# A change to a kernel

A Trainium2 kernel in raw Bass. Each change is traced through the code before it is run; then its result is given, and at the end why.

## The inputs

From the reference program:

~~~python
D_MODEL = 1024
BATCH = 1
SEQ = 512
DEPTH = 2
GRID_W = 64
Q_BLOCK = 128
ROPE_THETA = 10000.0
EPS = 1e-6
GQA_HEADS = 8
GQA_KV_HEADS = 2
GQA_GROUP = GQA_HEADS // GQA_KV_HEADS
GQA_HEAD_DIM = 64
GQA_WIDTH = GQA_HEADS * GQA_HEAD_DIM
GQA_KV_WIDTH = GQA_KV_HEADS * GQA_HEAD_DIM
MLA_HEADS = 8
MLA_Q_RANK = 256
MLA_KV_RANK = 128
MLA_NOPE_DIM = 64
MLA_ROPE_DIM = 32
MLA_V_DIM = 64
MLA_QK_DIM = MLA_NOPE_DIM + MLA_ROPE_DIM
MLA_WIDTH = MLA_HEADS * MLA_V_DIM
MIX_WIDTH = GQA_WIDTH + MLA_WIDTH
IN_SIZES = (GQA_WIDTH, GQA_KV_WIDTH, GQA_KV_WIDTH, MLA_Q_RANK, MLA_KV_RANK + MLA_ROPE_DIM)
IN_WIDTH = sum(IN_SIZES)
IN_OFFSETS = tuple(int(v) for v in np.cumsum(IN_SIZES)[:-1])
MEM_TOKENS = 256
MEM_HEADS = 4
MEM_HEAD_DIM = 128
MEM_WIDTH = MEM_HEADS * MEM_HEAD_DIM
N_EXPERTS = 16
EXPERT_FF = 512
EC_CAPACITY_FACTOR = 2
CHUNK = 64
D_MIX = D_MODEL
A_WIDTH = D_MIX // 4
A_HEADS = 4
A_HEAD_DIM = A_WIDTH // A_HEADS
A_BLOCK = 128
POOL_WINDOWS = (2, 4, 8, 16)
def setup_inputs(seed=0):
    out = dict(first_inputs(seed))
    for name, value in second_inputs(seed + 1).items():
        if name != "x":
            out[name + "_2"] = value
    return out
def setup_inputs(seed=0):
    import zlib
    import numpy as np
    out = dict(_drawn_inputs(seed))
    spreads = {}
    factors = {'ln_mem': 7.04, 'ln_mem_kv': 4.555, 'a_vnorm_g_2': 4.468, 'conv_b_2': 2.714}
    for name, (base, spread) in spreads.items():
        noise = np.random.default_rng([zlib.crc32(name.encode()), seed]).standard_normal(out[name].shape)
        drawn = base * np.exp(spread * noise) if base else spread * noise
        out[name] = __import__('jax').numpy.asarray(drawn.astype(out[name].dtype))
    for name, factor in factors.items():
        out[name] = (out[name] * factor).astype(out[name].dtype)
    return out
~~~

## The kernel

This version passes the check below. Parts that the changes do not touch are left out, as marked.

~~~python
from contextlib import ExitStack
import concourse.bass as bass
from concourse import mybir
F32 = mybir.dt.float32
F32R = mybir.dt.float32r
ALU = mybir.AluOpType
ACT = mybir.ActivationFunctionType
AX = mybir.AxisListType
EPS = 1e-6
KB = 1024
NT = 4
D = 1024
# ... lines 13 to 20 stand in the diff
V2 = dict(norm1=(0, 8), a_vnorm=(8, 2), b_scale=(10, 2), c_norm=(12, 4), norm2=(16, 8),
          conv_w=(24, 132), conv_b=(156, 44))
NV2 = 200
# ... lines 24 to 28 left out
OX, OH, OA, OST, OWH, OWL, OT, OC = (k * KB for k in (0, 16, 48, 136, 160, 172, 184, 196))
# ... lines 30 to 32 left out
    def mark(self, *keys):
        self.n += self.step
        for k in keys:
            self.val[k] = self.n
        return self.sem, self.step
    def point(self, *key):
        self.val[key] = self.n
    def at(self, *key):
        assert not self.strict or key in self.val, key
        return self.sem, self.val.get(key, 0)
# ... lines 43 to 47 left out
    def wait_ge(self, sem, value):
        if self.seen.get(id(sem), 0) < value:
            self.eng.wait_ge(sem, value)
            self.seen[id(sem)] = value
class Dry:
# ... lines 53 to 56 left out
    memset = dma_start = indirect_dma_start = wait_ge = then_inc = same
# ... lines 58 to 60 left out
class Order:
# ... lines 62 to 71 left out
    def do(self, *step):
        self.steps.append(step)
    def take(self):
        b = min((b for b in self.banks if not b["held"]), key=lambda b: b["since"])
        b["held"] = True
        b["n"] += 1
        return b["i"], b["n"] - 1
    def drop(self, u):
        b = self.banks[u[0]]
        assert b["held"] and b["n"] - 1 == u[1]
        self.turn += 1
        b["held"], b["since"] = False, self.turn
# ... lines 84 to 90 left out
    def load(self, after=None):
# ... lines 92 to 130 left out
    def tm(self, src, K, ntile, out, before={}):
# ... lines 132 to 149 left out
    def om(self, src, K, h, out, before={}):
# ... lines 151 to 369 left out
    def memory(self, l):
# ... lines 371 to 382 left out
        def vout(m, u, i):
            self.do("mem_v", l, m, u, i)
# ... lines 385 to 391 stand in the diff
            self.do("mem_q", l, j, u, i)
            self.drop(u)
# ... lines 394 to 437 left out
        def last():
            turn_p(6)
            values(2)
# ... lines 441 to 453 stand in the diff
        self.eload, self.ecur = NS, 0
        def used(i):
            if self.eload < n:
                self.do("eload", l, self.eload, ("chunk", i))
                self.eload += 1
            elif 3 <= i % NS < 3 + NSTAGE:
                self.limit = NCH
                self.load(("echunk", l, i))
        i, u = self.fm(("moe", l), None)
        assert self.split == self.cur == self.limit
        self.do("point", "router", l)
# ... lines 465 to 471 stand in the diff
        u = self.take()
        self.do("lg_turn", l, u)
# ... lines 474 to 486 left out
        xtok(1)
        u = self.take()
# ... lines 489 to 496 stand in the diff
        self.drop(u2)
# ... lines 498 to 527 stand in the diff
                    self.do("expert1", l, j, kc, o, u, a)
                    used(a)
                    used(a + 1)
            self.do("act", l, j, G, U)
            self.drop(G)
            self.drop(U)
        def tact(j):
# ... lines 535 to 553 stand in the diff
                self.do("scatter", l, j, f, u)
                self.do("add", ("e", l, j), f, u, ("scatter", l, j, f))
                self.drop(u)
                if j == 7:
                    self.prep(3 * l + 3, f)
        choose(0)
        turn_x(0)
        for j in range(8):
# ... lines 562 to 579 stand in the diff
    def mixer2(self, l):
        s = ("mix2", l)
# ... lines 582 to 785 left out
def f(ap):
    return ap.bitcast(F32)
class Layout:
    def __init__(self, nc, ps, dram):
        self.ps, self.dram = ps, dram
        n = [0]
        def at(name, off, shape, dt=F32):
            n[0] += 1
            return nc.alloc_sbuf_tensor_at(f"{name}_{n[0]}", shape, dt, offset=B0 + off)
        def A(name, off, shape, dt=F32):
            return at(name, OA + off, shape, dt)
        def T(name, off, shape, dt=F32):
            return at(name, OT + off, shape, dt)
# ... lines 799 to 809 left out
        self.st = at("st", oc, [128, 256])
# ... lines 811 to 820 left out
        self.nsq = [T("nsq0", 0, [128, 512]), T("nsq1", 2 * KB, [128, 512])]
        self.nrow = T("nrow", 8 * KB, [128, 512])
        self.nacc = T("nacc", 10 * KB, [128, 512])
        Rx, Rm = A("Rx", 52 * KB, [128, 512]), T("Rm", 4 * KB, [128, 512])
# ... lines 825 to 827 left out
        self.xt = at("xt", OH, [128, NT, D])
        c0 = self.c0
        self.ident = c0[:, C_ID:C_ID + 128]
# ... lines 831 to 833 left out
        self.iota = c0[:, C_IOTA:C_IOTA + 64]
        self.mhalf = c0[:, C_MH:C_MH + 16]
        self.stage = [at(f"stage{i}", OST + 4 * KB * i, [128, 1024]) for i in range(NSTAGE)]
        self.whi = [at(f"whi{i}", OWH + 4 * KB * i, [128, 1024], F32R) for i in range(NW)]
# ... lines 838 to 854 left out
        self.tmp = [T(f"tmp{i}", 2 * KB * i, [128, 512]) for i in range(6)]
        self.y1h = A("y1h", 8 * KB, [128, 4, 512], F32R)
        self.y1l = A("y1l", 0, [128, 4, 512], F32R)
        self.mq = at("mq", OH, [128, 8, 512])
        self.mk = at("mk", OH + 16 * KB, [128, 8, 512])
        Pr = [A(f"Pr{i}", (32, 42)[i] * KB, [128, 512]) for i in range(2)] + self.tmp[2:4]
        PT = [A(f"PT{i}", (60, 68, 34, 52)[i] * KB, [128, 4, 512]) for i in range(4)]
        self.mx = A("mx", 32 * KB, [128, 2, D])
        self.mj = A("mj", 40 * KB, [128, 2, D])
# ... lines 864 to 868 left out
        self.kT = A("kT", 24 * KB, [128, 4, 256])
        self.mV = A("V", 28 * KB, [128, 2, 512])
# ... lines 871 to 895 stand in the diff
        self.mask = T("mask", 5 * KB, [128, 4, 16])
        self.aff = T("aff", 10 * KB, [128, 4, 16])
        self.posT = T("posT", 10 * KB + 256, [128, 4, 16])
        self.lg = T("lg", 10 * KB + 512, [128, 4, 16])
        self.affr = T("affr", 10 * KB + 768, [128, 4, 8, 8], F32R)
        self.m8 = T("m8", 11 * KB + 768, [16, 8])
        self.lgT = T("lgT", 6 * KB, [16, 512])
# ... lines 903 to 919 left out
        self.xb = [T(f"xb{i}", 2112 * i, [128, 528]) for i in range(2)]
        self.t2 = [T(f"t2{i}", 4224 + 2 * KB * i, [128, 512]) for i in range(3)]
# ... lines 922 to 926 left out
        self.t3 = [T(f"t3{i}", 2 * KB * i, [128, 512]) for i in range(6)]
        self.fg = T("fg", 0, [128, D])
# ... lines 929 to 948 left out
    def expert(self, l, i):
        wg, wu, wd = self.dram["wg"], self.dram["wu"], self.dram["wd"]
# ... lines 951 to 957 left out
        if r < 16:
            kc, s, e = r // 4, r // 2 % 2, r % 2
# ... lines 960 to 980 left out
def vec1(M, l, n, k=0):
    c = l * NV1 + V1[n][0] + k
    return M.vecs[:, c:c + 1]
def vec2(M, l, n, k=0):
# ... lines 985 to 991 left out
def pe_program(eng, S, M, steps):
# ... lines 993 to 1008 left out
    for name, *a in steps:
# ... lines 1010 to 1269 left out
        elif name == "lg_turn":
# ... lines 1271 to 1273 left out
            for m in range(NT):
                t = pe.transpose(o[:, m * 16:(m + 1) * 16], M.lgT[:, m * 128:(m + 1) * 128], M.ident[0:16, 0:16])
            t.then_inc(*S.pe.mark(("lg_turn", l)))
        elif name == "softmax1":
# ... lines 1278 to 1280 left out
            for m in range(NT):
                t = pe.transpose(o[0:16, m * 128:(m + 1) * 128], M.aff[:, m, :], M.ident)
            t.then_inc(*S.pe.mark(("aff_turn", l)))
        elif name == "topk":
# ... lines 1285 to 1287 left out
            for m in range(NT):
                t = pe.transpose(o[:, m * 16:(m + 1) * 16], M.work[:, m * 128:(m + 1) * 128], M.ident[0:16, 0:16])
            t.then_inc(*S.pe.mark(("work_turn", l)))
        elif name == "count":
# ... lines 1292 to 1301 left out
            t.then_inc(*S.pe.mark(("count", l)))
# ... lines 1303 to 1311 left out
        elif name == "xt":
            m, half, u = a
            o = claim(u)
            for i in range(4):
                q.wait_ge(*S.dve.at("x", 9, 4 * half + i))
                t = pe.transpose(o[:, i * 128:(i + 1) * 128], M.x[:, 4 * half + i, m * 128:(m + 1) * 128], M.ident)
            t.then_inc(*S.pe.mark(("xt", m, half)))
        elif name == "gate":
            l, j, u = a
            o = claim(u)
# ... lines 1322 to 1337 stand in the diff
            if kc == 0:
                claim(u)
            w = []
            for e in range(2):
                q.wait_ge(*S.slot[(c + e) % NS].at("e", l, c + e))
                w.append(M.slots[l][(c + e) % NS])
            q.wait_ge(*S.act.at("xin", l, j, kc // 2))
            for kk in range(2):
# ... lines 1346 to 1352 stand in the diff
            l, j, u = a
            o = claim(u)
            q.wait_ge(*S.dve.at("hact", l, j))
            for i in range(4):
                t = pe.transpose(o[:, i * 128:(i + 1) * 128], M.hact[:, i * 128:(i + 1) * 128], M.ident)
            t.then_inc(*S.pe.mark(("tact", l, j)))
        elif name == "expert2":
            l, j, k, hs, Y, c = a
            w = []
            for e in range(2):
                q.wait_ge(*S.slot[(c + e) % NS].at("e", l, c + e))
                w.append(M.slots[l][(c + e) % NS])
            q.wait_ge(*S.act.at("eT", l, j))
            for h in hs:
                if k == 0:
                    claim(Y[h])
                for e in range(2):
                    r = slice(64 * e, 64 * e + 64)
                    t = pe.matmul(M.ps[Y[h][0]][r, :], M.eT[:, k, r], w[e][:, h * 512:(h + 1) * 512],
                                  start=k == 0, stop=k == 3)
            t.then_inc(*S.pe.mark(("e", l, c), ("e", l, c + 1), ("down", l, j), *(("down", l, j, h) for h in hs)))
        elif name == "scatter":
            l, j, i, u = a
            o = claim(u)[:, :]
            q.wait_ge(*S.dve.at("selT", l, j))
# ... lines 1378 to 1385 stand in the diff
            o = claim(u)
            q.wait_ge(*S.act.at("g_sq", l))
# ... lines 1388 to 1391 left out
        elif name == "g_rows":
            l, m, u = a
            o = claim(u)
            for j in range(2):
                q.wait_ge(*S.act.at("gelu_v", l, j))
                t = pe.transpose(o[:, j * 128:(j + 1) * 128], M.v[:, j, m * 128:(m + 1) * 128], M.ident)
# ... lines 1398 to 1422 left out
        elif name == "intra":
            l, h, j, u = a
            p, r = h // 2, slice(64 * (h % 2), 64 * (h % 2) + 64)
# ... lines 1426 to 1456 left out
def act_program(eng, S, M, steps):
    q, ac = Queue(eng), eng
    def copy(o, i, *keys, f=ACT.Copy, **kw):
        return ac.activation(o, i, f, **kw).then_inc(*S.act.mark(*keys))
    for name, *a in steps:
        if name == "point":
            S.act.point("point", *a)
        elif name == "start":
            ac.dma_start(M.c0[:, :], M.dram["c0"]).then_inc(*S.c0.mark(("c0",)))
            ac.dma_start(M.vecs[:, :], M.dram["vecs"]).then_inc(*S.vec.mark(("vec",)))
# ... lines 1467 to 1481 left out
        elif name == "whi":
            i, = a
            q.wait_ge(*S.stage[i % NSTAGE].at("load", i))
# ... lines 1485 to 1491 stand in the diff
            N = ntile * 128
            q.wait_ge(*S.pe.at("point", "attended", l))
# ... lines 1494 to 1529 left out
        elif name == "heads":
# ... lines 1531 to 1533 left out
            for g in range(2):
                r, o = slice(64 * g, 64 * g + 64), slice(64 - 64 * g, 128 - 64 * g)
# ... lines 1536 to 1656 left out
            q.wait_ge(*S.dve.at("lg", l))
            copy(M.lg[:, :, :], M.lg[:, :, :], ("exp", l), f=ACT.Exp)
# ... lines 1659 to 1664 stand in the diff
            copy(o, x, ("xtok", l, m, half), ("free",) + u)
# ... lines 1666 to 1674 stand in the diff
            q.wait_ge(*S.pe.at("gu", l, j, 0))
            if j:
                q.wait_ge(*S.dve.at("hact", l, j - 1))
            q.wait_ge(*S.dve.at("gate", l, j))
            copy(M.th[:, :], M.ps[G[0]][:, :], ("th", l, j), f=ACT.Tanh, scale=M.st[:, 168 + j:169 + j])
        elif name == "tact":
            l, j, u = a
            q.wait_ge(*S.pe.at("tact", l, j))
            if j:
                q.wait_ge(*S.pe.at("down", l, j - 1))
            copy(M.eT[:, :, :], M.ps[u[0]][:, :].rearrange("p (a s) -> p a s", a=4), ("eT", l, j), ("free",) + u)
        elif name == "yout":
# ... lines 1687 to 1695 stand in the diff
            q.wait_ge(*S.dve.at("rs", i))
            all_before(q, S, "mixer2", l)
# ... lines 1698 to 1781 left out
def pool_program(eng, S, M, steps):
    q, gp = Queue(eng), eng
# ... lines 1784 to 1786 left out
    def power(o, n, *keys):
        after_own()
        gp.tensor_tensor(o, o, M.mhalf[:, 0:n], ALU.pow).then_inc(*S.pool.mark(*keys))
    def row_scale(ns, m):
# ... lines 1791 to 1794 left out
        gp.tensor_scalar(o, M.st[:, m:m + 1], EPS, M.st[:, 4 + m:5 + m], ALU.add, ALU.add).then_inc(*S.pool.mark())
# ... lines 1796 to 1798 left out
    for name, *a in steps:
# ... lines 1800 to 1803 left out
        elif name == "prep":
# ... lines 1805 to 1811 left out
            gp.tensor_tensor(M.nacc[:, :], (M.nsq[0] if k == 1 else M.nacc)[:, :], M.nsq[k % 2][:, :], ALU.add).then_inc(
# ... lines 1813 to 1830 left out
        elif name == "head_rot":
# ... lines 1832 to 1837 left out
            gp.tensor_tensor(r, r, M.cosg[:, :], ALU.mult).then_inc(*S.pool.mark(("head_cos", l, tile)))
        elif name == "mk":
            l, p, u, i = a
            for h in (2 * p, 2 * p + 1):
# ... lines 1842 to 1845 left out
                gp.tensor_copy(M.mk[64:128, h, :], M.krope[64:128, :]).then_inc(*S.pool.mark(("mk", l, h)))
        elif name == "y":
            l, g, j, u = a
            if g == 0:
                q.wait_ge(*S.act.at("hi", ("y", l), j))
                after_own()
                gp.tensor_tensor(M.ygl[:, j, :], M.tmp[j % 2][:, :], f(M.ygh[:, j, :]), ALU.subtract).then_inc(
                    *S.pool.mark(("lo", ("y", l), j)))
        elif name == "mem_rows":
            l, = a
            for m in range(2):
# ... lines 1857 to 1859 left out
                gp.tensor_scalar(c, c, EPS, None, ALU.add).then_inc(*S.pool.mark())
                power(c, 1, ("mem_scale", l, m))
        elif name == "softmax0":
# ... lines 1863 to 1865 left out
            gp.memset(M.ones[:, :], 1.0).then_inc(*S.pool.mark(("ones", l)))
        elif name == "fetch":
            l, j = a
# ... lines 1869 to 1879 stand in the diff
            for t in M.xb + M.ps2:
                after_own()
                gp.memset(t[:, 0:16], 0.0).then_inc(*S.pool.mark(("edges", l)))
# ... lines 1883 to 1885 left out
            gp.memset(M.sg[64:128, :, 0:64], 0.0).then_inc(*S.pool.mark(("sg_zero", l)))
# ... lines 1887 to 1894 left out
def sp_program(eng, S, M, steps):
    q, sp = Queue(eng), eng
    for name, *a in steps:
        if name == "start":
            for m in range(NT):
                sp.dma_start(M.xn[:, m, :], M.dram["x"][m * 128:(m + 1) * 128, :]).then_inc(*S.x_in[m].mark(("x_in",)))
        elif name == "load":
            i, after = a
# ... lines 1903 to 1905 left out
            if after:
                q.wait_ge(*S.pe.at("e", *after[1:]))
            sp.dma_start(M.stage[i % NSTAGE][:, :], M.dram["wpk"][i]).then_inc(*S.stage[i % NSTAGE].mark(("load", i)))
        elif name == "start2":
            for i, t in enumerate((M.cosg, M.sing, M.mcs)):
                sp.dma_start(t[:, :], M.dram["rope1"][i]).then_inc(*S.rope.mark(("rope", 0)))
            sp.dma_start(M.lng[:, :], M.dram["fing"][0, 0:1, :].rearrange("a (k p) -> p (a k)", p=128),
                         allow_slow_non_contiguous=True).then_inc(
                *S.fing.mark(("fing", 0)))
        elif name == "mem_load":
            l, = a
            all_before(q, S, "attended", l)
            for m in range(2):
                sp.dma_start(M.mx[:, m, :], M.dram["mem"][m * 128:(m + 1) * 128, :]).then_inc(
                    *S.mem_in[m].mark(("mem", l)))
        elif name == "early":
            l, = a
            all_before(q, S, "memory", l)
            for i in (0, 1, 2, 9, 10, 11, 12):
# ... lines 1925 to 1932 stand in the diff
            elif after[0] == "chunk":
                q.wait_ge(*S.pe.at("e", l, after[1]))
            elif after[0] == "router":
                q.wait_ge(*S.pe.at("point", "router", l))
            elif after[0] == "turned":
# ... lines 1938 to 1940 left out
            sp.dma_start(M.slots[l][i % NS][:, :], M.expert(l, i)).then_inc(*S.slot[i % NS].mark(("e", l, i)))
        elif name == "xstore":
            l, m = a
            for h in range(2):
                q.wait_ge(*S.act.at("xtok", l, m, h))
# ... lines 1946 to 1952 stand in the diff
            l, = a
            all_before(q, S, "mixer2", l)
            s = M.dram["sgu"]
# ... lines 1956 to 1961 left out
            sp.dma_start(M.icnt[:, :, :], M.dram["pool"][:, 0:1024].rearrange("p (h t) -> p h t", h=2)).then_inc(
                *S.pool_in[0].mark(("pool", l)))
            sp.dma_start(M.B64[:, :], M.dram["pool"][:, 1024:1152]).then_inc(*S.pool_in[1].mark(("pool", l)))
            sp.dma_start(M.dt[:, :, :], M.dram["dtab"]).then_inc(*S.dtab.mark(("dtab", l)))
        elif name == "fg_load":
            q.wait_ge(*S.act.at("hi", ("inner", 1), 21))
            q.wait_ge(*S.dve.at("lo", ("inner", 1), 21))
            sp.dma_start(M.fg[:, :], M.dram["fing"][1]).then_inc(*S.fing.mark(("fing", 1)))
        elif name == "final":
            m, = a
            q.wait_ge(*S.dve.at("final", m))
            sp.dma_start(M.dram["out"][m * 128:(m + 1) * 128, :], M.xn[:, m, :]).then_inc(*S.out[m].mark(("out",)))
# ... lines 1974 to 1976 left out
def dve_program(eng, S, M, steps):
    q, ve = Queue(eng), eng
    def tt(o, a, b, op, *keys):
        ve.tensor_tensor(o, a, b, op).then_inc(*S.dve.mark(*keys))
    def stt(o, a, s, b, op0, op1, *keys):
        ve.scalar_tensor_tensor(out=o, in0=a, scalar=s, in1=b, op0=op0, op1=op1).then_inc(*S.dve.mark(*keys))
    def ts(o, a, s1, op0, *keys, s2=None, op1=None):
        if op1 is None:
            ve.tensor_scalar(o, a, s1, None, op0).then_inc(*S.dve.mark(*keys))
        else:
            ve.tensor_scalar(o, a, s1, s2, op0, op1).then_inc(*S.dve.mark(*keys))
    def after_own():
        q.wait_ge(S.dve.sem, S.dve.n)
    def share(kind, l, n):
# ... lines 1991 to 1993 left out
        ts(P, P, M.st[:, c + 3:c + 4], ALU.mult, ("share", kind, l, n))
# ... lines 1995 to 1998 left out
    def mshare(l, d):
# ... lines 2000 to 2003 left out
        for i in range(2):
            P = M.Pr["mem"][d % 2][:, i, :]
            ts(P, P, M.st[:, c + 6 + i:c + 7 + i], ALU.mult, ("mshare", l, d))
    q.wait_ge(*S.c0.at("c0"))
    q.wait_ge(*S.vec.at("vec"))
    for name, *a in steps:
# ... lines 2010 to 2015 left out
        elif name == "low":
# ... lines 2017 to 2021 left out
            stt(lo, M.x[:, k, :], gain(M, *src, k), f(hi), ALU.mult, ALU.subtract, ("lo", src, k))
# ... lines 2023 to 2028 left out
        elif name == "nstat":
            ns, u = a
            q.wait_ge(*S.pe.at("nstat", ns))
            ts(M.st[:, 0:4], M.ps[u[0]][:, 0:4], 1.0 / 1024, ALU.mult, ("nstat", ns), ("free",) + u, s2=EPS, op1=ALU.add)
        elif name == "nstat6":
# ... lines 2034 to 2036 left out
            ts(M.st[:, 0:4], two[:, :, 0], 1.0 / 1024, ALU.mult, ("nstat6", 0), s2=EPS, op1=ALU.add)
# ... lines 2038 to 2042 left out
            ts(M.st[:, 4:8], M.st[:, 4:8], 1.0 / 1024, ALU.mult, ("nstat6", 1), s2=EPS, op1=ALU.add)
            q.wait_ge(*S.pool.at("npow6", 1))
            tt(M.st[:, 8:12], M.st[:, 0:4], M.st[:, 4:8], ALU.mult, ("rows6",))
        elif name == "nrows":
# ... lines 2047 to 2051 left out
            for part, c in ((0, 8), (1, 0)) if ns == 6 else ((0, 0),):
                r = M.nacc if part else M.nrow
                ve.tensor_copy(r[:, :].rearrange("p (a f) -> p a f", a=NT),
                               M.st[:, c:c + NT].unsqueeze(2).to_broadcast([128, NT, 128])).then_inc(
# ... lines 2056 to 2062 left out
        elif name == "wlo":
            i, = a
            q.wait_ge(*S.whi.at("w", i))
            q.wait_ge(*S.stage[i % NSTAGE].at("load", i))
# ... lines 2067 to 2073 stand in the diff
            (s, l), us, ntile, k0 = a
            N = ntile * 128
            for k, u in enumerate(us, k0):
                hi, lo = M.acts[s, l][k]
                q.wait_ge(*S.act.at("hi", (s, l), k))
                stt(lo[:, 0:N], M.ps[u[0]][:, 0:N], gain(M, s, l, k), f(hi[:, 0:N]), ALU.mult, ALU.subtract,
# ... lines 2080 to 2097 left out
        elif name == "lnf":
# ... lines 2099 to 2103 left out
            stt(o, o, M.lng[:, k:k + 1], M.R0[:, :], ALU.mult, ALU.mult, ("lnf", k))
        elif name == "stat":
# ... lines 2106 to 2108 left out
            ts(M.st[:, col:col + NT * n], M.ps[u[0]][:, 0:NT * n], mul, ALU.mult, ("stat", l, tile), ("free",) + u, s2=EPS,
               op1=ALU.add)
        elif name == "oscale":
# ... lines 2112 to 2114 left out
            ts(M.st[:, 16 + 4 * g:20 + 4 * g], M.ps[u[0]][:, 0:4], 1.0 / 512, ALU.mult, ("oscale", l, g), ("free",) + u,
               s2=EPS, op1=ALU.add)
        elif name == "rows":
# ... lines 2118 to 2123 left out
            ve.tensor_copy(r[:, :].rearrange("p (a f) -> p a f", a=NT * n),
                           M.st[:, col:col + NT * n].unsqueeze(2).to_broadcast([128, NT * n, 128 // n])).then_inc(
# ... lines 2126 to 2251 left out
        elif name == "mem_rows":
            l, = a
            for m in range(2):
                q.wait_ge(*S.pool.at("mem_scale", l, m))
                ts(M.mj[:, m, :], M.mx[:, m, :], M.st[:, 12 + m:13 + m], ALU.mult, ("mj", l, m))
            if l == 0:
                ve.tensor_tensor_scan(M.identr[:, :], M.one.to_broadcast([128, 128]), M.ident, 0.0, ALU.mult, ALU.add).then_inc(
# ... lines 2259 to 2262 left out
                stt(M.token[:, :], M.iota[:, 0:4], 128.0, M.st[:, 255:256].to_broadcast([128, 4]), ALU.mult, ALU.subtract)
                ve.tensor_copy(M.identr[:, :], M.ident).then_inc(*S.dve.mark(("token",)))
        elif name == "softmax0":
# ... lines 2266 to 2271 left out
            tt(M.lg[:, :, :], v, M.st[:, 16:20].unsqueeze(2).to_broadcast([128, 4, 16]), ALU.subtract, ("free",) + u)
            after_own()
            q.wait_ge(*S.pool.at("npow", 3 * l + 2))
            tt(M.lg[:, :, :], M.lg[:, :, :], M.st[:, 0:4].unsqueeze(2).to_broadcast([128, 4, 16]), ALU.mult, ("lg", l))
            ve.tensor_tensor_scan(M.upto[:, :], M.one.to_broadcast([128, 128]), M.ident, 0.0, ALU.mult, ALU.add).then_inc(
                *S.dve.mark(("upto", l)))
        elif name == "softmax1":
# ... lines 2279 to 2284 left out
            tt(M.aff[:, :, :], M.lg[:, :, :], M.st[:, 24:28].unsqueeze(2).to_broadcast([128, 4, 16]), ALU.mult, ("aff", l))
        elif name == "topk":
# ... lines 2287 to 2298 left out
            ts(M.mask[:, :, :], M.ps[u2[0]][:, 0:64].rearrange("p (m e) -> p m e", m=4), 0.0, ALU.is_lt, ("mask", l),
               ("free",) + u2)
        elif name == "count":
            l, u = a
            q.wait_ge(*S.pe.at("count", l))
# ... lines 2304 to 2317 stand in the diff
            aff = M.aff[:, :, :].rearrange("p m (j e) -> p (m j) e", e=2)
            rs = M.st[:, 0:4].unsqueeze(2).to_broadcast([128, 4, 8])
            q.wait_ge(*S.dve.at("aff", l))
            ve.tensor_copy(ap[:, :, :, 0], aff).then_inc(*S.dve.mark())
            ts(M.affr[:, :, :, 4], rs, 0.5, ALU.mult)
            ve.tensor_copy(M.affr[:, :, :, 6:8], M.token[:, :].unsqueeze(2).unsqueeze(3).to_broadcast([128, 4, 8, 2])).then_inc(
# ... lines 2324 to 2326 left out
            stt(M.affr[:, :, :, 5], rs, 0.5, f(M.affr[:, :, :, 4]), ALU.mult, ALU.subtract, ("affr", l))
        elif name == "gate":
            l, j, u = a
            o = M.ps[u[0]]
            q.wait_ge(*S.pe.at("gate", l, j))
            ve.tensor_copy(M.idx[:, j:j + 1], o[:, 6:7]).then_inc(*S.dve.mark(("idx", l, j)))
            ve.tensor_copy(M.st[:, 184 + j:185 + j], o[:, 6:7]).then_inc(*S.dve.mark())
            for e in range(2):
                r = slice(64 * e, 64 * e + 64)
# ... lines 2336 to 2339 left out
            ts(M.st[:, 176 + j:177 + j], h, h, ALU.mult, ("gate", l, j), s2=2.0, op1=ALU.mult)
        elif name == "selT":
            l, j = a
            if j == 0:
                q.wait_ge(*S.pe.at("gate", l, 7))
                ts(M.row[:, 0, 0:8], M.iota[:, 0:8], 64.0, ALU.mult, s2=-65.0, op1=ALU.add)
                after_own()
                ve.tensor_copy(M.st[:, 192:200], M.row[:, 0, 0:8]).then_inc(*S.dve.mark())
                after_own()
# ... lines 2349 to 2357 stand in the diff
            q.wait_ge(*S.act.at("th", l, j))
            stt(M.th[:, :], M.th[:, :], 1.0, M.ps[G[0]][:, :], ALU.add, ALU.mult, ("free",) + G)
            after_own()
            q.wait_ge(*S.pe.at("gu", l, j, 1))
            if j:
                q.wait_ge(*S.pe.at("tact", l, j - 1))
            stt(M.hact[:, :], M.th[:, :], M.st[:, 176 + j:177 + j], M.ps[U[0]][:, :], ALU.mult, ALU.mult,
# ... lines 2365 to 2377 stand in the diff
            q.wait_ge(*S.pe.at("g_stat", l))
            ts(M.st[:, 16:20], M.ps[u[0]][:, 0:4], 1.0 / 256, ALU.mult, ("g_stat", l), ("free",) + u, s2=EPS, op1=ALU.add)
        elif name == "g_rows":
# ... lines 2381 to 2383 left out
            ts(M.vtok[:, m, :], M.ps[u[0]][:, 0:256], M.st[:, 16 + m:17 + m], ALU.mult, ("vtok", l, m), ("free",) + u)
        elif name == "g_mix":
# ... lines 2386 to 2388 left out
            stt(M.v[:, j, :].rearrange("p (m t) -> p m t", m=4), M.ps[u[0]][:, :].rearrange("p (m t) -> p m t", m=4),
                vec2(M, l, "a_vnorm", j), M.bias[:, j, :].unsqueeze(1).to_broadcast([128, 4, 128]), ALU.mult, ALU.add,
                ("g_mix", l, j), ("free",) + u)
        elif name == "means":
            l, j = a
            X, w, c = M.xb[j], M.ps2[0], M.ps2[1]
            W = slice(16, 528)
# ... lines 2396 to 2503 left out
        elif name == "final":
# ... lines 2505 to 2508 left out
            stt(M.xn[:, m, :], M.xt[:, m, :], M.st[:, 8 + m:9 + m], M.fg[:, :], ALU.mult, ALU.mult, ("final", m))
def build(nc, x_in, mem_in, wpk, wg, wu, wd, vecs_in, c0_in, rope1_in, rope2_in, dtab_in, pool_in, sgu_in,
          fing_in, out):
    with ExitStack() as ctx:
        sems = []
        def signal(name, step=1):
            s = Signal(ctx.enter_context(nc.semaphore(name)), step)
            sems.append(s)
            return s
        S = Semaphores(signal)
        ps = [ctx.enter_context(nc.psum_tensor(f"ps{i}", [128, 512], F32)) for i in range(8)]
        M = Layout(nc, ps, dict(x=x_in, mem=mem_in, wpk=wpk, wg=wg, wu=wu, wd=wd, vecs=vecs_in, c0=c0_in, rope1=rope1_in,
                                rope2=rope2_in, dtab=dtab_in, pool=pool_in, sgu=sgu_in, fing=fing_in, out=out,
                                xrow=[nc.dram_tensor(f"xrow{l}", (512, D), F32, kind="Internal").ap() for l in range(2)]))
# ... lines 2523 to 2544 left out
class Semaphores:
    def __init__(self, signal):
        self.pe, self.act, self.dve, self.pool = (signal(f"{e}_done") for e in ("pe", "act", "dve", "pool"))
        self.whi, self.wlo = signal("w_high"), signal("w_low")
        self.c0, self.vec = signal("const_in", 16), signal("vecs_in", 16)
        self.x_in = [signal(f"x_in{m}", 16) for m in range(NT)]
        self.out = [signal(f"out{m}", 16) for m in range(NT)]
# ... lines 2552 to 2558 stand in the diff
        self.pool_in = [signal(f"pool_in{m}", 16) for m in range(2)]
def _consts(np):
# ... lines 2561 to 2567 left out
    c0[:, C_RT:C_RT + 128] = R.T
# ... lines 2569 to 2574 left out
    def axial(rot):
        ad = rot // 2
        inv = (np.float32(10000.0) ** (-np.arange(0, ad, 2, dtype=np.float32) / np.float32(ad))).astype(np.float32)
        row, col = (t // 64).astype(np.float32), (t % 64).astype(np.float32)
        return np.concatenate([row[:, None] * inv, col[:, None] * inv], axis=1).astype(np.float32)
    rope1 = np.zeros((3, 128, 512), np.float32)
    a = axial(64).T
    rope1[0] = np.tile(np.cos(a), (4, 1))
    rope1[1] = np.tile(np.sin(a), (4, 1))
    a = axial(32).T
# ... lines 2585 to 2588 left out
    a = (t.astype(np.float32)[:, None] * inv).astype(np.float32).T
# ... lines 2590 to 2685 left out
~~~

## The check

Each version is built for the chip and then run in the instruction-level simulator with its race detector on. The run must end, and the outputs must be finite and agree with the reference within bounds. A version can fail by a data race, a semaphore race, a deadlock, NaN or inf, wrong values, a read of memory that it has not written, or a refusal by the build. The simulator fills memory that was never written with NaN and refuses most reads of bytes that still belong to an earlier tile.

## Change 1, to the kernel above

~~~diff
--- before.py
+++ after.py
@@ -13,8 +13,7 @@
 NSTAGE = 6
 NW = 3
 LAG = 5
-NS = 34
-NX = 2
+NS = 39
 V1 = dict(ln_mix=(0, 8), ln_mem=(8, 8), ln_mem_kv=(16, 8), ln_ffn=(24, 8), qn=(32, 1), kn=(33, 1),
           mla_q=(34, 2), mla_kv=(36, 1), on=(37, 8))
 NV1 = 45
@@ -385,7 +384,7 @@
             self.drop(u)
         self.tm(("memkv", l), 8, 2, vout)
         self.do("point", "mem_kv", l)
-        for i in range(13, 17):
+        for i in range(19, 23):
             self.do("eload", l, i, ("mem_kv",))
         def query(j):
             i, u = self.fm(("mem", l), ns)
@@ -441,13 +440,16 @@
             turn_p(7)
             values(3)
             self.do("point", "mem_done", l)
-            for i in range(17, 25):
+            for i in range(23, 31):
                 self.do("eload", l, i, ("mem_done",))
         self.om(("mo", l), 4, 0, self.residual(3 * l + 2), {1: last})
         self.om(("mo", l), 4, 1, self.residual(3 * l + 2))
         assert self.split == self.limit
         for j in range(NSTAGE):
             self.do("eload", l, 3 + j, ("split", self.limit - NSTAGE + j))
+        self.do("point", "mem_out", l)
+        for j in range(31, 35):
+            self.do("eload", l, j, ("mem_out",))
     def moe(self, l):
         self.do("point", "moe", l)
         n = 192
@@ -465,7 +467,7 @@
         u2 = self.take()
         self.do("nstat", 3 * l + 2, u2)
         self.drop(u2)
-        for j in range(28, 34):
+        for j in range(17, 19):
             self.do("eload", l, j, ("router",))
         self.do("logits", l, u, i)
         self.drop(u)
@@ -489,8 +491,10 @@
         self.do("softmax1", l, u)
         xtok(len(parts))
         self.do("point", "turned", l)
-        for j in range(25, 28):
+        for j in range(35, 38):
             self.do("eload", l, j, ("turned",))
+        for j in range(13, 17):
+            self.do("eload", l, j, ("stored",))
         u2 = self.take()
         self.do("topk", l, u, u2)
         self.drop(u)
@@ -498,30 +502,30 @@
         u2 = self.take()
         self.do("count", l, u2)
         self.drop(u2)
-        def choose(g):
-            self.do("select", l, g)
-            if g == 0:
+        self.do("eload", l, 38, ("count",))
+        def choose(j):
+            self.do("select", l, j)
+            if j == 0:
                 self.do("affr", l)
-            for j in (2 * g, 2 * g + 1):
-                u = self.take()
-                self.do("gate", l, j, u)
-                self.drop(u)
-                if j < NX:
-                    self.do("fetch", l, j)
+            u = self.take()
+            self.do("gate", l, j, u)
+            self.drop(u)
+            if j < 2:
+                self.do("fetch", l, j)
         def turn_x(j):
             for h in range(2):
                 u = self.take()
                 self.do("xT", l, j, h, u)
                 self.drop(u)
-            if j + NX < 8:
-                self.do("fetch", l, j + NX)
+            if 0 < j < 7:
+                self.do("fetch", l, j + 1)
         def gate_up(j):
             G, U = self.take(), self.take()
             for kc in range(4):
                 if kc == 3 and 0 < j:
                     tact(j - 1)
-                if (j, kc) in ((0, 1), (0, 3), (1, 1)):
-                    choose(2 * j + kc // 2 + 1)
+                if 0 < 4 * j + kc < 8:
+                    choose(4 * j + kc)
                 for o, u in enumerate((G, U)):
                     a = self.ecur
                     self.ecur += 2
@@ -535,19 +539,20 @@
             u = self.take()
             self.do("tact", l, j, u)
             self.drop(u)
-        def down(j):
-            Y = [self.take(), self.take()]
-            for hs in (((0,), (1,)) if j == 7 else ((0, 1),)):
-                for k in range(4):
-                    a = self.ecur + 2 * k
-                    self.do("expert2", l, j, k, hs, Y, a)
-                    if 1 in hs:
-                        used(a)
-                        used(a + 1)
-                for h in hs:
-                    self.do("yout", l, j, h, Y[h])
-                    self.drop(Y[h])
-            self.ecur += 8
+        def down(j, hs=(0, 1)):
+            if 0 in hs:
+                self.Y = [self.take(), self.take()]
+            for k in range(4):
+                a = self.ecur + 2 * k
+                self.do("expert2", l, j, k, hs, self.Y, a)
+                if 1 in hs:
+                    used(a)
+                    used(a + 1)
+            for h in hs:
+                self.do("yout", l, j, h, self.Y[h])
+                self.drop(self.Y[h])
+            if 1 in hs:
+                self.ecur += 8
         def scatter(j):
             for f in range(8):
                 u = self.take()
@@ -562,18 +567,19 @@
             gate_up(j)
             if j < 7:
                 turn_x(j + 1)
+            if j > 1:
+                scatter(j - 2)
             if j:
                 self.do("selT", l, j - 1)
-                if j > 1:
-                    scatter(j - 2)
                 down(j - 1)
         tact(7)
+        self.do("rope_load", l)
+        down(7, (0,))
+        scatter(6)
         self.do("selT", l, 7)
-        scatter(6)
-        self.do("rope_load", l)
         for _ in range(2):
             self.do_split()
-        down(7)
+        down(7, (1,))
         self.do_split()
         self.do("point", "experts", l)
         scatter(7)
@@ -871,25 +877,24 @@
         mPr = [A(f"mP{i}", 32 * KB + 2 * KB * i, [128, 2, 256]) for i in range(2)]
         mPT = [A(f"mPT{i}", 36 * KB + 4 * KB * i, [128, 2, 512]) for i in range(3)]
         self.Pr, self.PT = {"mix": Pr, "mem": mPr}, {"mix": PT, "mem": mPT}
-        self.xtk = A("xtk", 0, [128, NT, D])
-        self.Yh = [A(f"Yh{i}", 4 * i * KB, [128, 1024], F32R) for i in range(2)]
-        self.SelT = [A(f"SelT{i}", (8 + 2 * i) * KB, [128, 512], F32R) for i in range(3)]
-        self.row = A("row", 14 * KB, [128, 8, 64])
-        self.Yl = [T(f"Yl{i}", 4 * i * KB, [128, 1024], F32R) for i in range(2)]
-        self.Sel = T("Sel", 0, [128, 4, 256], F32R)
+        self.xtk = at("xtk", OWH, [128, NT, D])
+        self.xin = at("xin", OH, [128, 8, 128])
+        self.hact = at("hact", OH + 4 * KB, [128, 512])
+        self.eT = at("hT", OH + 6 * KB, [128, 4, 128])
+        self.xr = at("xr", OH + 8 * KB, [128, D])
+        self.Yh = at("Yh", OH + 12 * KB, [128, 1024], F32R)
+        self.row = at("row", OH + 28 * KB, [128, 8, 64])
+        self.SelT = at("SelT", OH + 30 * KB, [128, 512], F32R)
+        self.Sel = T("Sel", 4 * KB, [128, 4, 256], F32R)
+        self.Yl = T("Yl", 4 * KB, [128, 1024], F32R)
         self.th = T("th", 8 * KB, [128, 512])
-        self.xin = at("xin", OH, [128, 2, 8, 128])
-        self.hact = at("hact", OH + 8 * KB, [128, 512])
-        self.eT = at("hT", OH + 10 * KB, [128, 4, 128])
-        self.xr = [at(f"xr{i}", OH + (12 + 4 * i) * KB, [128, D]) for i in range(NX)]
         early = [A(f"ws{i}", (64 + 4 * i) * KB, [128, 1024]) for i in range(6)]
-        wq = [A(f"wq{i}", (48 + 4 * i) * KB, [128, 1024]) for i in range(4)]
-        wa = [A(f"wa{i}", (16 + 4 * i) * KB, [128, 1024]) for i in range(8)]
-        wt = [at(f"wt{i}", OH + (20 + 4 * i) * KB, [128, 1024]) for i in range(3)]
+        wa = [A(f"wa{i}", 4 * i * KB, [128, 1024]) for i in range(16)]
         wr = [at(f"wr{i}", OWH + 4 * KB * i, [128, 1024]) for i in range(6)]
+        wt = [at(f"wt{i}", OH + (16 + 4 * i) * KB, [128, 1024]) for i in range(3)] + [T("wt3", 0, [128, 1024])]
         ws = at("ws6", OC + 1408, [128, 1024])
         self.slots = [early[0:3] + [self.stage[(38 * (l + 1) + i) % NSTAGE] for i in range(NSTAGE)] + early[3:] + [ws] +
-                      wq + wa + wt + wr for l in range(2)]
+                      wr + wa[12:] + wa[4:12] + wa[0:4] + wt for l in range(2)]
         self.work = T("work", 2 * KB, [16, 512])
         self.upto = T("upto", 4 * KB, [128, 128])
         self.ones = T("ones", 4 * KB + 512, [128, 128])
@@ -1322,16 +1327,16 @@
             q.wait_ge(*S.dve.at("affr", l))
             r = slice(j % 2 * 128, j % 2 * 128 + 128)
             for m in range(NT):
-                q.wait_ge(*S.dve.at("select", l, j // 2, m))
+                q.wait_ge(*S.dve.at("select", l, j, m))
                 t = pe.matmul(o[:, 0:8], M.Sel[:, m, r], M.affr[:, m, j, :], start=m == 0, stop=m == NT - 1)
             t.then_inc(*S.pe.mark(("gate", l, j)))
         elif name == "xT":
             l, j, h, u = a
             o = claim(u)
-            q.wait_ge(*S.xr[j % NX].at("xr", l, j))
+            q.wait_ge(*S.xr.at("xr", l, j))
             for i in range(4):
                 c = (4 * h + i) * 128
-                t = pe.transpose(o[:, i * 128:(i + 1) * 128], M.xr[j % NX][:, c:c + 128], M.ident)
+                t = pe.transpose(o[:, i * 128:(i + 1) * 128], M.xr[:, c:c + 128], M.ident)
             t.then_inc(*S.pe.mark(("xT", l, j, h)))
         elif name == "expert1":
             l, j, kc, half, u, c = a
@@ -1346,7 +1351,7 @@
                 k = 2 * kc + kk
                 for e in range(2):
                     r = slice(64 * e, 64 * e + 64)
-                    t = pe.matmul(M.ps[u[0]][r, :], M.xin[:, j % 2, k, r], w[e][:, kk * 512:(kk + 1) * 512],
+                    t = pe.matmul(M.ps[u[0]][r, :], M.xin[:, k, r], w[e][:, kk * 512:(kk + 1) * 512],
                                   start=k == 0, stop=k == 7)
             t.then_inc(*S.pe.mark(("e", l, c), ("e", l, c + 1), ("gu", l, j, half)))
         elif name == "tact":
@@ -1378,8 +1383,8 @@
             q.wait_ge(*S.act.at("Yh", l, j, i // 4))
             q.wait_ge(*S.dve.at("Yl", l, j, i // 4))
             c = slice(i * 128, i * 128 + 128)
-            pe.matmul(o, M.Yh[j % 2][:, c], M.SelT[j % 3][:, :], start=True, stop=False)
-            t = pe.matmul(o, M.Yl[j % 2][:, c], M.SelT[j % 3][:, :], start=False, stop=True)
+            pe.matmul(o, M.Yh[:, c], M.SelT[:, :], start=True, stop=False)
+            t = pe.matmul(o, M.Yl[:, c], M.SelT[:, :], start=False, stop=True)
             t.then_inc(*S.pe.mark(("scatter", l, j, i)))
         elif name == "g_stat":
             l, u = a
@@ -1485,7 +1490,7 @@
             if i >= NW:
                 q.wait_ge(*S.pe.at("w", i - NW))
             if i in (38, 76):
-                q.wait_ge(*S.pe.at("e", i // 38 - 1, 169))
+                q.wait_ge(*S.pe.at("e", i // 38 - 1, 174))
             ac.activation(M.whi[i % NW][:, :], M.stage[i % NSTAGE][:, :], ACT.Copy).then_inc(*S.whi.mark(("w", i)))
         elif name == "feat":
             (s, l), us, ntile, k0 = a
@@ -1659,6 +1664,7 @@
         elif name == "xtok":
             l, m, half, u = a
             q.wait_ge(*S.pe.at("xtok", l, m, half))
+            q.wait_ge(*S.pe.at("point", "router", l))
             all_before(q, S, "moe", l)
             o = M.xtk[:, m, half * 512:half * 512 + 512].rearrange("p (c k r) -> p c k r", c=2, k=2)
             x = M.ps[u[0]][:, :].rearrange("p (c r k) -> p c k r", c=2, k=2)
@@ -1666,9 +1672,9 @@
         elif name == "xT":
             l, j, h, u = a
             q.wait_ge(*S.pe.at("xT", l, j, h))
-            if j > 1:
-                q.wait_ge(*S.pe.at("gu", l, j - 2, 1))
-            copy(M.xin[:, j % 2, 4 * h:4 * h + 4, :], M.ps[u[0]][:, :].rearrange("p (k s) -> p k s", k=4),
+            if j:
+                q.wait_ge(*S.pe.at("gu", l, j - 1, 1))
+            copy(M.xin[:, 4 * h:4 * h + 4, :], M.ps[u[0]][:, :].rearrange("p (k s) -> p k s", k=4),
                  ("xin", l, j, h), ("free",) + u)
         elif name == "act":
             l, j, G, U = a
@@ -1687,9 +1693,9 @@
             l, j, h, u = a
             q.wait_ge(*S.pe.at("down", l, j, h))
             q.wait_ge(*S.dve.at("gate", l, j))
-            if j > 1:
-                q.wait_ge(*S.pe.at("scatter", l, j - 2, 7))
-            copy(M.Yh[j % 2][:, h * 512:(h + 1) * 512], M.ps[u[0]][:, :], ("Yh", l, j, h),
+            if j:
+                q.wait_ge(*S.pe.at("scatter", l, j - 1, 7))
+            copy(M.Yh[:, h * 512:(h + 1) * 512], M.ps[u[0]][:, :], ("Yh", l, j, h),
                  scale=M.st[:, 160 + j:161 + j])
         elif name == "gelu_v":
             l, j, u, i = a
@@ -1869,11 +1875,11 @@
             q.wait_ge(*S.dve.at("idx", l, j))
             for m in range(NT):
                 q.wait_ge(*S.xrow[m].at("xrow", l))
-            if j >= NX:
-                q.wait_ge(*S.pe.at("xT", l, j - NX, 1))
-            gp.indirect_dma_start(M.xr[j % NX][:, :], None, M.dram["xrow"][l][:, :],
+            if j:
+                q.wait_ge(*S.pe.at("xT", l, j - 1, 1))
+            gp.indirect_dma_start(M.xr[:, :], None, M.dram["xrow"][l][:, :],
                                   bass.IndirectOffsetOnAxis(M.idx[:, j:j + 1], 0)).then_inc(
-                *S.xr[j % NX].mark(("xr", l, j)))
+                *S.xr.mark(("xr", l, j)))
         elif name == "m2_zero":
             l, = a
             q.wait_ge(*S.pe.at("nturn", 6 + 2 * l, int(l == 0)))
@@ -1925,8 +1931,13 @@
                 sp.dma_start(M.slots[l][i][:, :], M.expert(l, i)).then_inc(*S.slot[i].mark(("e", l, i)))
         elif name == "eload":
             l, i, after = a
-            if after[0] in ("mem_kv", "mem_done"):
+            if after[0] in ("mem_kv", "mem_done", "mem_out"):
                 q.wait_ge(*S.pe.at("point", after[0], l))
+            elif after[0] == "count":
+                q.wait_ge(*S.pe.at("count", l))
+            elif after[0] == "stored":
+                for m in range(NT):
+                    q.wait_ge(*S.xrow[m].at("xrow", l))
             elif after[0] == "split":
                 q.wait_ge(*S.whi.at("w", after[1]))
                 q.wait_ge(*S.wlo.at("w", after[1]))
@@ -1946,7 +1957,7 @@
             sp.dma_start(M.dram["xrow"][l][m * 128:(m + 1) * 128, :], M.xtk[:, m, :]).then_inc(*S.xrow[m].mark(("xrow", l)))
         elif name == "rope_load":
             l, = a
-            q.wait_ge(*S.pe.at("e", l, 182))
+            q.wait_ge(*S.pe.at("e", l, 168))
             for i, t in enumerate((M.cosg, M.sing)):
                 sp.dma_start(t[:, :], M.dram[("rope1", "rope2")[l]][i]).then_inc(*S.rope.mark(("rope", l + 1)))
         elif name == "m2_load":
@@ -2067,7 +2078,7 @@
             if i >= NW:
                 q.wait_ge(*S.pe.at("w", i - NW))
             if i in (38, 76):
-                q.wait_ge(*S.pe.at("e", i // 38 - 1, 169))
+                q.wait_ge(*S.pe.at("e", i // 38 - 1, 174))
             ve.tensor_tensor(M.wlo[i % NW][:, :], M.stage[i % NSTAGE][:, :], f(M.whi[i % NW][:, :]),
                              ALU.subtract).then_inc(*S.wlo.mark(("w", i)))
         elif name == "feat":
@@ -2304,14 +2315,15 @@
             tt(M.posT[:, :, :], M.ps[u[0]][:, 0:64].rearrange("p (m e) -> p m e", m=4), M.mask[:, :, :], ALU.mult,
                ("posT", l), ("free",) + u)
         elif name == "select":
-            l, g = a
+            l, j = a
             q.wait_ge(*S.dve.at("posT", l))
-            if g:
-                q.wait_ge(*S.pe.at("gate", l, 2 * g - 1))
+            if j > 1:
+                q.wait_ge(*S.pe.at("gate", l, j - 2))
             for m in range(NT):
-                pb = M.posT[:, m, 4 * g:4 * g + 4].unsqueeze(2).to_broadcast([128, 4, 64])
-                tt(M.Sel[:, m, :].rearrange("p (e s) -> p e s", e=4), pb,
-                   M.iota.unsqueeze(1).to_broadcast([128, 4, 64]), ALU.is_equal, ("select", l, g, m))
+                pb = M.posT[:, m, 2 * j:2 * j + 2].unsqueeze(2).to_broadcast([128, 2, 64])
+                r = slice(j % 2 * 128, j % 2 * 128 + 128)
+                tt(M.Sel[:, m, r].rearrange("p (e s) -> p e s", e=2), pb,
+                   M.iota.unsqueeze(1).to_broadcast([128, 2, 64]), ALU.is_equal, ("select", l, j, m))
         elif name == "affr":
             l, = a
             ap = M.affr[:, :, :, 0:4].rearrange("p m j (e n) -> p (m j) e n", n=2)
@@ -2349,9 +2361,9 @@
                 tt(M.row[:, :, :], M.iota.unsqueeze(1).to_broadcast([128, 8, 64]),
                    M.st[:, 192:200].unsqueeze(2).to_broadcast([128, 8, 64]), ALU.add)
                 after_own()
-            if j > 2:
-                q.wait_ge(*S.pe.at("scatter", l, j - 3, 7))
-            ts(M.SelT[j % 3][:, :], M.row[:, :, :].rearrange("p a b -> p (a b)"), M.st[:, 184 + j:185 + j], ALU.is_equal,
+            if j:
+                q.wait_ge(*S.pe.at("scatter", l, j - 1, 7))
+            ts(M.SelT[:, :], M.row[:, :, :].rearrange("p a b -> p (a b)"), M.st[:, 184 + j:185 + j], ALU.is_equal,
                ("selT", l, j))
         elif name == "act":
             l, j, G, U = a
@@ -2365,13 +2377,13 @@
                 ("hact", l, j), ("free",) + U)
         elif name == "yout":
             l, j, h, u = a
-            if j > 1:
-                q.wait_ge(*S.pe.at("scatter", l, j - 2, 7))
+            if j:
+                q.wait_ge(*S.pe.at("scatter", l, j - 1, 7))
             if j == 0:
                 q.wait_ge(*S.pe.at("gate", l, 7))
             o = slice(h * 512, (h + 1) * 512)
             q.wait_ge(*S.act.at("Yh", l, j, h))
-            stt(M.Yl[j % 2][:, o], M.ps[u[0]][:, :], M.st[:, 160 + j:161 + j], f(M.Yh[j % 2][:, o]), ALU.mult,
+            stt(M.Yl[:, o], M.ps[u[0]][:, :], M.st[:, 160 + j:161 + j], f(M.Yh[:, o]), ALU.mult,
                 ALU.subtract, ("Yl", l, j, h), ("free",) + u)
         elif name == "g_stat":
             l, u = a
@@ -2552,7 +2564,7 @@
         self.stage = [signal(f"stage_in{i}", 16) for i in range(NSTAGE)]
         self.slot = [signal(f"expert_in{i}", 16) for i in range(NS)]
         self.xrow = [signal(f"rows_out{m}", 16) for m in range(NT)]
-        self.xr = [signal(f"rows_in{i}", 16) for i in range(NX)]
+        self.xr = signal("rows_in", 16)
         self.rope, self.fing, self.dtab = signal("rope_in", 16), signal("fing_in", 16), signal("dtab_in", 16)
         self.mem_in = [signal(f"mem_in{m}", 16) for m in range(2)]
         self.sgu = [signal(f"sgu_in{m}", 16) for m in range(3)]
~~~

### Trace

1. The diff in order.
 - `NS` goes 34 to 39; `NX` is dropped.
 - `eload` indices are renumbered, with new triggers `mem_out`, `stored` and `count`.
 - `choose` works per expert pair j; `fetch` moves; `down` takes `hs` and keeps `self.Y`.
 - The moe loop puts `scatter(j - 2)` before `selT`, and the tail becomes `down(7, (0,))`, `scatter(6)`, `selT 7`, two splits, `down(7, (1,))`.
 - Layout: `xtk` goes to OWH; `xin`, `xr`, `Yh`, `SelT`, `Yl` become single buffers; `Sel` and `Yl` sit at T 4 KB; the slot list is reordered.
 - PE, ACT, Pool and DVE waits follow single buffering; the split wait goes 169 to 174, the rope wait 182 to 168.
 - `xr` becomes one semaphore.

2. Slot list. 3 + 6 + 3 + 1 + 6 (`wr`) + 4 (`wa[12:]`) + 8 (`wa[4:12]`) + 4 (`wa[0:4]`) + 4 (`wt`) = 39. Initial loads are 0-2 and 9-12 (early), 19-22, 23-30, 3-8, 31-34, 17-18, 35-37, 13-16 and 38, each index once. The count agrees with `NS`.

3. Constants. `wr` is slots 13-18, whose last chunks are 156 + 13..18 = 169..174, so 174 is right for overwriting OWH. The old 169 was 136 + 33, the same rule. The old rope wait 182 is 170 + 12 (slot 12), and the new 168 is 156 + 12. Both hold.

4. Is `xtk` over `whi` safe? `xtok` on ACT gains `q.wait_ge(*S.pe.at("point", "router", l))`, after PE's last weight use. Slots 13-16, the same bytes, load after all four `xrow` semaphores. Slots 17 and 18 lie beyond the 16 KB of `xtk`. Closed, taking the left-out `xtok` helper to issue the stores.

5. OH map in KB: `xin` 0-4, `hact` 4-6, `eT` 6-8, `xr` 8-12, `Yh` 12-16, `wt` 16-28, `row` 28-30, `SelT` 30-32. No overlap. T map: `wt3` is 0-4, `Sel` and `Yl` are 4-8, `th` is 8-10.

6. Does `Sel` at T 4-8 destroy `upto`, `ones`, `mask` or `lgT` too early? `select` waits `S.dve.at("posT", l)`, and `posT` follows PE's `count`, the last reader of the first three; `lgT` was read by earlier transposes. `Yl` over `Sel` is held by `if j == 0: q.wait_ge(*S.pe.at("gate", l, 7))`. `wt3` over `work` waits `count`, after `work_turn` in PE order; the Trainium skill says matmuls complete in program order. Closed.

7. `choose`: 0 before the loop, 1-3 at j=0 kc=1..3, 4-7 at j=1 kc=0..3. Halves of `Sel` alternate, and `select` j waits gate j-2. `fetch` runs 0 and 1 from `choose`, then 2..7 from `turn_x(1)`..`turn_x(6)`; each waits `xT` of j-1, and that transpose waited the previous transfer. One gather is in flight on `rows_in`. Closed.

8. Single `xin`: ACT's `xT` j waits `gu` j-1, which PE issues before it, since `turn_x(j + 1)` follows `gate_up(j)`. Closed.

9. Single `Yh`/`Yl`/`SelT` inside the loop. At j=2 the steps are `scatter(0)`, `selT 1`, `down(1)`. `yout` for j=1 waits `scatter(0, 7)`, already earlier in every engine's step list. At j=7: `scatter(5)`, `selT 6`, `down(6)`; the wait is on `scatter(5, 7)`, earlier. The loop order fits the waits.

10. Does the tail keep that order? The steps are `tact(7)`, `rope_load`, `down(7, (0,))`, `scatter(6)`, `selT 7`. `down(7, (0,))` emits `yout` (7, 0). On DVE that is now
`if j: q.wait_ge(*S.pe.at("scatter", l, j - 1, 7))`,
that is `scatter(6, 7)`, a step emitted later. ACT's `yout` carries the same wait. The former wait was on scatter j-2, which is scatter 5, already done.

11. Can PE reach `scatter(6, 7)` while DVE and ACT stand still? `scatter(6)` takes and drops one bank for each of 8 features:
`self.do("scatter", ...)`, `self.do("add", ("e", l, j), f, u, ...)`, `self.drop(u)`.
There are 8 banks. `self.Y[1]` is still held, because only `Y[0]` is dropped in the `(0,)` call. Seven remain for eight scatters, and one of the seven is the `Y[0]` bank.

12. Who frees those banks? `Y[0]` is freed by DVE's `stt(M.Yl...)` with `("free",) + u`, behind the wait of step 10. The adds into x are taken as DVE work: the x marks are read as `S.dve.at("x", 9, ...)`, and the Trainium skill says GpSimd has no PSUM access. They follow `yout` (7, 0) in the DVE list, so none can run. ACT is parked on the same wait, so an add there would not help.

13. By hand: `take` picks the free bank with the smallest `since`. `Y[0]` was dropped last, so f=0..5 take the six other banks, f=6 takes the `Y[0]` bank, and f=7 takes the bank of f=0. `claim` (body left out) is what consumes the `free` marks. At f=6 PE waits for `Y[0]` to be freed; DVE first needs ACT's and its own wait on `scatter(6, 7)`; PE cannot issue f=7. The cycle is closed. Even with `Y[0]` free from the start, f=7 would need an add that DVE has not reached.

14. Could waits of earlier steps cover it? A `Queue` skips a wait only for a value already seen. `scatter(6, 7)` is a later PE count than anything DVE has waited for, so the wait is real.

15. Weighing: slots, bytes, selection and gathers all close on printed lines. The tail wait points forward in step order, and banks run out before PE can satisfy it; this is met on every schedule, in layer 0. Forecast: PE, ACT and DVE wait on each other for ever near the end of the first expert stage.

Verdict before the run: it deadlocks (chance of passing: 4 in 100).

### Result

The version deadlocked.

~~~text
DeadlockException: Deadlock detected!
simulate(): machine quiescent with 52 timeline(s) still parked — deadlock:
  core 0 I-12805: parked on SemWait { wait: SyncWait { sync_type: semaphore, id: 100, ant_name: Some("pe_done"), wait_mode: sem_ge_imm, wait_value: Some(467), wait_reg: None }, receive_overhead_ns: 8 }
  core 0 I-16268: parked on SemWait { wait: SyncWait { sync_type: semaphore, id: 100, ant_name: Some("pe_done"), wait_mode: sem_ge_imm, wait_value: Some(467), wait_reg: None }, receive_overhead_ns: 11 }
  core 0 I-20046: parked on SemWait { wait: SyncWait { sync_type: semaphore, id: 101, ant_name: Some("act_done"), wait_mode: sem_ge_imm, wait_value: Some(363), wait_reg: None }, receive_overhead_ns: 8 }
[cut]
~~~

## Trying a fix

Step 10's tail wait is the fault: two timelines are parked on `pe_done` 467, likely ACT and DVE waiting for `scatter(6, 7)`; the owner of the `act_done` 363 line cannot be told. The repair must put `scatter(6)` before `down(7, (0,))`, because single `Yh` and `Yl` forbid the reverse.

~~~diff
--- before.py
+++ after.py
@@ -575,6 +575,6 @@
         tact(7)
         self.do("rope_load", l)
+        scatter(6)
         down(7, (0,))
-        scatter(6)
         self.do("selT", l, 7)
         for _ in range(2):
~~~

`scatter(6)` now reads `Yh`, `Yl` and `SelT` before `yout` for j=7 waits for it, as the loop does for every earlier j. It runs before `self.Y` is taken, so its eight banks are free to rotate, and `selT` 7 still follows it. `down(7, (1,))` stays separate. The remaining risk is a race in the moved buffers that the deadlock hid, or a left-out line that depends on the old layout; the printed waits cover the new overlaps. Chance of passing: 83 in 100.

The patched version passed the check.

The pass confirms the tail cycle and shows no second fault; the patched version was not run on a chip. The patch cures the fault but orders a little more than needed: "must put `scatter(6)` before `down(7, (0,))`" is false, since of the steps that `down(7, (0,))` emits only `yout` touches `Yh` and `Yl`. It gives up issuing the first half's matmuls ahead of `scatter(6)`. "Every earlier j" leaves out j=0, which has no such wait.

## Why change 1 failed

The deciding rule is from the code: an engine runs its steps in list order, so a wait must not name a step whose own progress needs later steps of the waiting engine. Before the change, two buffers of `Yh` and `Yl` and a wait on `j - 2` kept that wait backward, and so did the old tail, which put `scatter(6)` before `down(7)`; change 1 took away both. A chip, not run, would hang too, since the cycle is one of semaphores; the Trainium skill lists an unsatisfiable set of waits as a cause of hangs.

The trace in hindsight. The forecast before the first run was right. Steps 10 to 13 decided it: the forward wait, seven banks for eight scatters, and f=6 landing on the `Y[0]` bank. The recounts hold: 39 slots, 174 = 156 + 18, 168 = 156 + 12. Step 6 is false in "PE's `count`, the last reader of the first three": `mask` is read later by DVE's own `posT` multiply; its verdict stands, because `select` waits for `posT`. Step 7 is false in "each waits `xT` of j-1" for fetch 0, which waits for no `xT`; its verdict stands, because no gather comes before it in its layer and its wait for `idx` follows PE's earlier work. Step 3 rested on the left-out places of `cosg` and `sing`, step 4 on the left-out `xtok` helper, and step 13 on the left-out bodies of `claim` and of the `add` step. Step 15 is therefore false in "all close on printed lines". The closures of steps 4 to 9 are supported by the simulator pass of the patched version, which keeps those lines, but not for a chip.

To carry over. When double buffers become single and a reuse wait moves from `j - 2` to `j - 1`, check wherever the step order departs from the loop's, as at its tail, that the awaited step comes before the waiting one in the step list, and otherwise that it can finish without any later step of the waiting engine, the freeing of PSUM banks included.
